# A change to a kernel

A Trainium2 kernel in Tile for eight cores. Each change is traced through the code before it is run; then its result is given, and at the end why.

## The inputs

From the reference program:

~~~python
D_MODEL = 1024
BATCH = 1
SEQ = 256
DEPTH = 2
GRID_W = 64
CTX_LEN = 256
N_EVEN = (DEPTH + 1) // 2
N_ODD = DEPTH // 2
N_MOD = 6
EPS = 1e-6
NEG_BIG = -1e9
LB_MIN = 1e-30
HG_WIDTH = D_MODEL // 2
HG_HEAD_DIM = 128
HG_HEADS = HG_WIDTH // HG_HEAD_DIM
HG_CHUNK = 64
RG_WIDTH = D_MODEL - HG_WIDTH
RG_BLOCKS = 8
RG_BLOCK = RG_WIDTH // RG_BLOCKS
RG_CONV = 4
RG_C = 8.0
EVEN_SPLITS = (HG_WIDTH, HG_WIDTH, HG_WIDTH, HG_WIDTH, HG_WIDTH, RG_WIDTH, RG_WIDTH)
EVEN_IN = 5 * HG_WIDTH + 2 * RG_WIDTH
NA_HEADS = 16
NA_HEAD_DIM = D_MODEL // NA_HEADS
NA_KR = 8
NA_KC = 16
NA_QB = 16
NA_CB = NA_QB + NA_KC
D_FF = 2816
N_EXPERTS = 8
TOP_K = 2
D_FF_EXPERT = 2816
kernel_name = "hybrid_hgrn2_rglru_natten_moe_dit"
~~~

The reference program's inputs, by name, type and shape, before any split over the cores:

~~~text
x: bfloat16 [1, 256, 1024]
c: bfloat16 [1, 1024]
ctx: bfloat16 [1, 256, 1024]
c_ctx: bfloat16 [1024]
w_mod: bfloat16 [2, 1024, 6144]
b_mod: bfloat16 [2, 6144]
norm_mix_g: bfloat16 [2, 1024]
norm_ffn_g: bfloat16 [2, 1024]
ev_w_in: bfloat16 [1, 1024, 3584]
ev_w_out: bfloat16 [1, 1024, 1024]
hg_lb_logits: bfloat16 [1, 2, 512]
hg_onorm_g: bfloat16 [1, 512]
rg_conv_w: bfloat16 [1, 4, 512]
rg_conv_b: bfloat16 [1, 512]
rg_wa: bfloat16 [1, 2, 8, 64, 64]
rg_ba: bfloat16 [1, 2, 512]
rg_wx: bfloat16 [1, 2, 8, 64, 64]
rg_bx: bfloat16 [1, 2, 512]
rg_lambda: bfloat16 [1, 2, 512]
na_w_qkv: bfloat16 [1, 1024, 3072]
na_w_o: bfloat16 [1, 1024, 1024]
na_q_g: bfloat16 [1, 64]
na_k_g: bfloat16 [1, 64]
na_rpb: bfloat16 [1, 16, 15, 31]
ffn_w1: bfloat16 [1, 1024, 2816]
ffn_w3: bfloat16 [1, 1024, 2816]
ffn_w2: bfloat16 [1, 2816, 1024]
moe_router: bfloat16 [1, 1024, 8]
moe_w1: bfloat16 [1, 8, 1024, 2816]
moe_w3: bfloat16 [1, 8, 1024, 2816]
moe_w2: bfloat16 [1, 8, 2816, 1024]
~~~

## The kernel

This version passes the check below. Parts that the changes do not touch are left out, as marked.

~~~python
from contextlib import ExitStack
import ml_dtypes
import numpy as np
import concourse.bass as bass
from concourse import mybir
BF = mybir.dt.bfloat16
F32 = mybir.dt.float32
U32 = mybir.dt.uint32
AF = mybir.ActivationFunctionType
ALU = mybir.AluOpType
AXL = mybir.AxisListType
AX8 = ("core_a", "core_b", "hbm")
EPS = 1e-6
LOG_LB_MIN = float(np.log(1e-30))
LCLAMP = -5.3
GROUPS = [list(range(8))]
DBG = None
LINES = None
def input_shard_spec():
    return {
        "c": (None, AX8),
        "c_ctx": (AX8,),
# ... lines 23 to 39 left out
def _bf(a):
    return np.ascontiguousarray(a).astype(ml_dtypes.bfloat16)
# ... lines 42 to 57 left out
def _static_consts():
    p = np.arange(128)
    ident = np.eye(128)
    ones = np.ones((128, 128))
# ... lines 62 to 69 left out
    iota = np.tile(np.arange(256)[None, :] - 256, (128, 1))
# ... lines 71 to 76 left out
def _gate_consts():
    out = np.zeros((2, 128, 2), np.float32)
    out[0, :, 0] = 0.5
    out[1, :, 0] = 0.7978845608028654
    out[1, :, 1] = 0.044715 * 0.7978845608028654
    return out
NC = 96
def kernel(tc, ins, outs):
# ... lines 85 to 87 left out
        def __init__(self, eng):
            self.eng = eng
# ... lines 90 to 93 left out
            def g(*a, **k):
                inst = f(*a, **k)
                if LINES is not None and getattr(inst, "ins", None) is not None:
                    import sys
                    LINES[inst.ins.name] = sys._getframe(1).f_lineno
                if getattr(inst, "ins", None) is not None:
                    tc.keep_in_program_order(inst)
                return inst
            return g
    V, S, T, G = (Pinned(e) for e in (nc.vector, nc.scalar, nc.tensor, nc.gpsimd))
# ... lines 104 to 112 left out
    def pool(name, **kw):
        return es.enter_context(tc.tile_pool(name=name, bufs=1, **kw))
    def dbg(name, ap):
        if DBG is not None:
            shape = list(ap.shape)
            t = nc.dram_tensor("dbg_" + name, shape, ap.dtype)
            nc.sync.dma_start(out=t[:], in_=ap)
            DBG.append("dbg_" + name)
    ACT_SETS = {0: (AF.Exp, AF.Tanh), 6: (AF.Exp, AF.Ln), 18: (AF.Silu, AF.Tanh)}
    TABLED = (AF.Exp, AF.Ln, AF.Tanh, AF.Silu)
    act_state = {"set": None, "load": None, "used": [], "n": 0}
    def order(after, before):
        tc.add_manual_dep(after.ins, before.ins.name,
                          mybir.DependencyInfo(mybir.DependencyClass.NoSync, mybir.DependencyReason.SCHED_ONLY),
                          reason="program order")
    def act_set(i, after=()):
        act_state["n"] += 1
        inst = S.add_instruction(mybir.InstLoadActFuncSet(
            act_func_set_id=i, name=nc.get_next_instruction_name(), engine=mybir.EngineType.Activation))
        for (u, f) in act_state["used"]:
            if f not in ACT_SETS[i]:
                order(inst, u)
        for u in after:
            order(inst, u)
        if act_state["load"] is not None:
            order(inst, act_state["load"])
        act_state.update(set=i, load=inst, used=[])
    def act(o, i, f, **kw):
        inst = S.activation(o, i, f, **kw)
        if f in TABLED:
            assert f in ACT_SETS[act_state["set"]], (f, act_state["set"])
            order(inst, act_state["load"])
            act_state["used"].append((inst, f))
        return inst
    bulk = []
    def load(o, i, eng=None, lag=2, after=None):
# ... lines 149 to 151 left out
        if len(bulk) >= lag:
            tc.add_manual_dep(
# ... lines 154 to 156 left out
        if after is not None:
            tc.add_manual_dep(
# ... lines 159 to 163 left out
    with es:
        P0 = pool("persist")
        PSP = es.enter_context(tc.tile_pool(name="psum", bufs=6, space=bass.MemoryType.PSUM))
        def ps(dtype=F32, tag="ps"):
            return PSP.tile([128, 512 if dtype == F32 else 1024], dtype, tag=tag, name=tag, bufs=6 if tag == "ps" else 2)
        cs = P0.tile([128, 1408], BF, name="cs")
        ident, ones = cs[:, 0:128], cs[:, 128:256]
# ... lines 171 to 176 left out
        mods = P0.tile([128, 2, 6, 8, 2], F32, name="mods")
        vecT = P0.tile([128, 48], F32, name="vecT")
        bmT = P0.tile([128, 96], F32, name="bmT")
        AB = P0.tile([128, 4, 8, 2], F32, name="AB")
        hres = P0.tile([128, 8, 32], F32, name="hres")
        gres = P0.tile([128, 8, 32], F32, name="gres")
        epst = P0.tile([128, 1], F32, name="epst")
        wqkv = P0.tile([128, 8, 384], BF, name="wqkv")
        rout = P0.tile([128, 8, 8], BF, name="rout")
        bias = P0.tile([128, 2, 2, 256], BF, name="bias")
        mw1a = P0.tile([128, 8, 1408], BF, name="mw1a")
        us1 = [P0.tile([128, 8, 32], BF, name=f"us1_{s}") for s in range(2)]
        rbuf = [P0.tile([128, 8, 8, 32], BF, name=f"rbuf{i}") for i in range(4)]
        flat = [b[:].rearrange("p r k f -> p r (k f)") for b in rbuf]
        r0, r3, r5 = [rbuf[0][:], rbuf[1][:]], [rbuf[2][:], rbuf[3][:]], [rbuf[2][:], rbuf[3][:]]
        r4, r6, r7, r8, r9 = [flat[0], flat[1]], flat[0], flat[1], flat[2], flat[3]
        rA = P0.tile([128, 8, 32], F32, name="rA")
        rB = P0.tile([128, 8, 160], F32, name="rB")
        rG = P0.tile([128, 8, 64], BF, name="rG")
        r7g = P0.tile([128, 8, 1], BF, name="r7g")
        gate = rG[:].rearrange("p r (t f) -> p r t f", t=2)
        r2 = [P0.tile([128, 8, 2, 32], BF, name=f"r2_{s}") for s in range(2)]
        cc = es.enter_context(tc.collective(
            replica_groups=GROUPS,
            shared_outs=[rA[:], rB[:], rG[:], r2[0][:], r2[1][:], r7g[:]] + [b[:] for b in rbuf], sems=22))
        (sA, sB, sG, s20, s21, s00, s01, s30, s31, s40, s41, s50, s51, s60, s61, s7, s7g, s80, s81, s90, s91, s41b) = cc.sems
        s6, s8, s9 = [s60, s61], [s80, s81], [s90, s91]
        s0, s2, s3, s4, s5 = [s00, s01], [s20, s21], [s30, s31], [s40, s41], [s50, s51]
# ... lines 205 to 207 left out
        def rstd_of(pss, n, mean_div, pl, rows=128):
            t = pl.tile([rows, n], F32, tag="rst", name="rst", bufs=2)
            act(t[:], pss, AF.Ln, scale=1.0 / mean_div, bias=epst[0:rows, 0:1])
            r = pl.tile([rows, n], F32, tag="rsd", name="rsd", bufs=2)
            act(r[:], t[:], AF.Exp, scale=-0.5)
            return r
        def norm_first(h, ab, who, pl):
            sq = pl.tile([128, 8, 32], BF, tag=f"nsq{who}", name="nsq")
            act(sq[:], h[:], AF.Square)
            ha = pl.tile([128, 8, 32], F32, tag=f"nha{who}", name="nha")
            V.tensor_tensor(out=ha[:], in0=h[:], in1=AB[:, ab, :, who:who + 1].to_broadcast([128, 8, 32]), op=ALU.mult)
            p = ps()
            for k in range(8):
                T.matmul(p[:, 0:32], lhsT=ones, rhs=sq[:, k, :], start=(k == 0), stop=(k == 7))
            return ha, rstd_of(p[:, 0:32], 32, 1024.0, pl)
        def norm_second(st, ab, who, outs_):
            ha, r = st
            V.tensor_tensor(out=ha[:], in0=ha[:], in1=r[:].unsqueeze(1).to_broadcast([128, 8, 32]), op=ALU.mult)
            shift = mods[:, ab // 2, 0 if ab % 2 == 0 else 3, :, who:who + 1].to_broadcast([128, 8, 32])
            for o in outs_:
                V.tensor_tensor(out=o, in0=ha[:], in1=shift, op=ALU.add)
        def norm_mod(h, ab, who, pl, outs_):
            norm_second(norm_first(h, ab, who, pl), ab, who, outs_)
        def gated_add(h, p, layer, chunk, who, pl):
            t = pl.tile([128, 8, 32], F32, tag=f"gadd{who}", name="gadd")
            V.tensor_tensor(out=t[:], in0=p[:, 0:256].rearrange("p (k f) -> p k f", k=8),
                            in1=mods[:, layer, chunk, :, who:who + 1].to_broadcast([128, 8, 32]), op=ALU.mult)
            V.tensor_tensor(out=h[:], in0=h[:], in1=t[:], op=ALU.add)
        def warm(rhs, n):
            p = ps(tag="rg")
            for _ in range(n):
                T.matmul(p[:, 0:rhs.shape[-1]], lhsT=ident, rhs=rhs, start=True, stop=True)
        def proj_send(dst, terms):
            for q in range(4):
                p = ps()
# ... lines 243 to 250 left out
                else:
                    S.copy(o, i_)
        def sum_parts(r):
            p = ps()
            for i in range(8):
                T.matmul(p[:, 0:256], lhsT=ident, rhs=r[:, i, :], start=(i == 0), stop=(i == 7))
            return p
        es0 = ExitStack()
        B0 = es0.enter_context(tc.tile_pool(name="early", bufs=1, side="right"))
        wout = B0.tile([128, 8, 1024], BF, name="wout")
        f13 = B0.tile([128, 2, 2816], BF, name="f13")
        f1, f3 = (f13[:, i, :].rearrange("p (k f) -> p k f", k=8) for i in range(2))
        f2 = B0.tile([128, 3, 1024], BF, name="f2")
        B2 = es0.enter_context(tc.tile_pool(name="ffn", bufs=1, side="right"))
        res = (gres, hres)
        mst = [{}, {}]
        def merge_sum(s):
            v = r2[s][:].rearrange("p (j e) t f -> p t j e f", e=2)
            m = B2.tile([128, 2, 4, 32], F32, name="m", tag=f"m{s}")
            V.tensor_tensor(out=m[:], in0=v[:, :, :, 0, :], in1=v[:, :, :, 1, :], op=ALU.add)
            sqh = B2.tile([128, 4, 32], BF, name="sqh", tag=f"sqh{s}")
            act(sqh[:], m[:, 0], AF.Square)
            pn = ps()
            for k in range(4):
                T.matmul(pn[:, 0:32], lhsT=ones, rhs=sqh[:, k, :], start=(k == 0), stop=(k == 3))
            mst[s].update(m=m, r=rstd_of(pn[:, 0:32], 32, 512.0, B2))
        def merge_gate(s, part):
            m, r = mst[s]["m"], mst[s]["r"]
            if part == 0:
                mg = B2.tile([128, 8, 32], BF, name="mg", tag=f"mg{s}")
                V.tensor_tensor(out=m[:, 0], in0=m[:, 0], in1=gate[:, 0:4, s, :], op=ALU.mult)
                V.tensor_tensor(out=mg[:, 4:8, :], in0=m[:, 1], in1=gate[:, 4:8, s, :], op=ALU.mult)
                mst[s]["mg"] = mg
                return
            mg = mst[s]["mg"]
            V.tensor_tensor(out=mg[:, 0:4, :], in0=m[:, 0], in1=r[:].unsqueeze(1).to_broadcast([128, 4, 32]), op=ALU.mult)
            p = ps()
            for f in range(8):
# ... lines 289 to 292 left out
        def merge_norm(s):
            gated_add(res[s], mst[s]["p"], 0, 2, 1 - s, B2)
            mst[s]["st"] = norm_first(res[s], 1, 1 - s, B2)
        def merge_send(s):
            us = B2.tile([128, 8, 32], BF, name="us", tag=f"us{s}")
            norm_second(mst[s]["st"], 1, 1 - s, [us[:]])
            inc = cc.remote_dma_broadcast_einops(r3[s], us[:], remote_sem=s3[s], repeat="R p k f -> S p R k f")
            cc.wait_inc(s3[s], inc, acquire=[r3[s]])
        hid = [B2.tile([128, 3, 256], BF, name=f"hid{s}") for s in range(2)]
        wd = (128, 128, 96)
        def ffn_in(s, j):
            w = wd[j]
            p = ps()
            for (o, wt) in ((0, f1), (256, f3)):
                for k in range(8):
                    T.matmul(p[0:w, o:o + 256], lhsT=wt[:, k, 128 * j:128 * j + w], rhs=r3[s][:, :, k, :],
                             start=(k == 0), stop=(k == 7))
            return p
        def ffn_act(s, j, p):
            w = wd[j]
            sl = B2.tile([128, 256], F32, name="sl", tag=f"sl{j % 2}")
            act(sl[0:w, :], p[0:w, 0:256], AF.Silu)
            V.tensor_tensor(out=hid[s][0:w, j, :], in0=sl[0:w, :], in1=p[0:w, 256:512], op=ALU.mult)
        def ffn_out(s):
            ysd = B2.tile([128, 8, 8, 32], BF, name="ysd", tag="ysd")
            proj_send(ysd, lambda f: [(f2[0:wd[j], j, 128 * f:128 * f + 128], hid[s][0:wd[j], j, :]) for j in range(3)])
            inc = cc.remote_dma_broadcast_einops(r4[s], ysd[:].rearrange("p S k f -> p S (k f)"), remote_sem=s4[s],
                                                 rearrange="R p S f -> S p R f")
            cc.wait_inc(s4[s], inc, acquire=[r4[s]])
        def next_send(s, st):
            norm_second(st, 2, 1 - s, [us1[s][:]])
            inc = cc.remote_dma_broadcast_einops(r5[s], us1[s][:], remote_sem=s5[s], repeat="R p k f -> S p R k f")
            cc.wait_inc(s5[s], inc, acquire=[r5[s]])
        D0 = es.enter_context(tc.tile_pool(name="dr", bufs=1, space=bass.MemoryType.DRAM))
        scr = D0.tile([30, 128], BF, name="scr")
        esS = ExitStack()
        B1 = esS.enter_context(tc.tile_pool(name="scan", bufs=1))
        cvec = B1.tile([2, 128], BF, name="cvec")
        wmA = B1.tile([128, 2048], BF, name="wmA")
        win_sb = B1.tile([128, 8, 640], BF, name="win_sb")
        cd = B1.tile([128, 1152], BF, name="cd")
        bm = B1.tile([96, 128], BF, name="bm")
        vec = B1.tile([36, 128], BF, name="vec")
        vec2 = B1.tile([10, 128], BF, name="vec2")
        xo = B1.tile([64, 1024], BF, name="xo")
        wab = B1.tile([128, 2, 128], BF, name="wab")
        rp = B1.tile([30, 128], BF, name="rp")
        gc = B1.tile([128, 2], F32, name="gc")
        halves = "r (a f) -> r a f"
        def dup(ap, rows):
            return bass.AP(ap.tensor, ap.offset, [[64, rows], [0, 2], [1, 64]])
        wi = ins["ev_w_in"][0]
        def wsl(off, n):
            return wi[:, bass.ds(off, n)].rearrange("(k p) f -> p k f", p=128)
        nc.sync.dma_start(out=cvec[0:1, :], in_=ins["c"][:, :])
        nc.sync.dma_start(out=cvec[1:2, :], in_=ins["c_ctx"][:].unsqueeze(0))
        nc.sync.dma_start(out=cs[:, 0:256], in_=cs_d[:, 0:256])
        load(wmA[:], ins["w_mod"][0, :, 0:2048])
        for (o, i) in ((xo[0:32, :], ins["ctx"][0, bass.ds(pid * 32, 32), :]),
# ... lines 352 to 371 left out
        pc = ps(BF, "rg")
        T.transpose(pc[:, 0:2], cvec[:], ident[0:2, 0:2])
        warm(cs[:, 0:256], 6)
        cT = B1.tile([128, 2], F32, name="cT")
        V.tensor_copy(cT[:], pc[:, 0:2])
        cth = B1.tile([128, 2], F32, name="cth")
        act(cth[:], cT[:], AF.Exp, scale=-1.0)
        V.tensor_scalar(out=cth[:], in0=cth[:], scalar1=1.0, scalar2=None, op0=ALU.add)
        V.reciprocal(out=cth[:], in_=cth[:])
        csil = B1.tile([128, 2], BF, name="csil")
        V.tensor_tensor(out=csil[:], in0=cth[:], in1=cT[:], op=ALU.mult)
        ssq = B1.tile([64, 1], F32, name="ssq")
        junk = B1.tile([64, 1024], BF, name="junk")
# ... lines 385 to 388 left out
        mA = B1.tile([128, 32], F32, name="mA")
        mac = V.tensor_copy(mA[:], pA[:, 0:32])
        inc = cc.remote_dma_broadcast_einops(rA[:], mA[:], remote_sem=sA, repeat="R p f -> S p R f")
        cc.wait_inc(sA, inc, acquire=[rA[:]])
        load(win_sb[:, :, 256:384], wsl(1536 + hh * 128, 128), lag=4, after=mac)
        load(win_sb[:, :, 0:128], wsl(hh * 128, 128), lag=4)
# ... lines 395 to 409 left out
        mB = B1.tile([128, 160], F32, name="mB")
        wmr = []
        for q in range(5):
            wmr.append(f13[:, q, 0:2048] if q < 2 else f2[:, 0:2, :].rearrange("p a f -> p (a f)") if q == 2
                       else B1.tile([128, 2048], BF, name=f"wmr{q}")[:])
# ... lines 415 to 427 left out
        V.tensor_scalar(out=xn[:], in0=xo[:], scalar1=rx[:, 0:1], scalar2=None, op0=ALU.mult)
# ... lines 429 to 445 left out
        V.tensor_reduce(out=mflat[:, 0:16, :].rearrange("p a w -> p (a w)"),
                        in_=rA[:].rearrange("p r f -> p f r"), axis=AXL.X, op=ALU.add)
        V.tensor_tensor(out=mflat[:, 0:16, :], in0=mflat[:, 0:16, :],
                        in1=bmT[:, 0:16].unsqueeze(2).to_broadcast([128, 16, 2]), op=ALU.add)
        def make_A(ab, layer, chunk, grow, E=V):
            E.tensor_scalar(out=AB[:, ab], in0=mods[:, layer, chunk], scalar1=1.0, scalar2=None, op0=ALU.add)
            E.tensor_tensor(out=AB[:, ab], in0=AB[:, ab],
                            in1=vecT[:, grow:grow + 8].unsqueeze(2).to_broadcast([128, 8, 2]), op=ALU.mult)
        make_A(0, 0, 1, 0)
        uT = B1.tile([128, 8, 512], BF, name="uT")
        for s in range(2):
            who = 1 - s
            ut = B1.tile([128, 8, 32], F32, name=f"ut{s}")
            uo = B1.tile([128, 8, 32], BF, name=f"uo{s}")
# ... lines 460 to 462 left out
            inc = cc.remote_dma_broadcast_einops(r0[s], uo[:], remote_sem=s0[s], repeat="R p k f -> S p R k f")
            cc.wait_inc(s0[s], inc, acquire=[r0[s]])
        pv2 = ps(BF, "rg")
        T.transpose(pv2[:, 0:10], vec2[:], ident[0:10, 0:10])
        V.tensor_copy(vecT[:, 36:46], pv2[:, 0:10])
        warm(wmA[:, 0:256], 24)
        def gather_u(s):
            for q in range(4):
                V.tensor_copy(uT[:, 2 * q:2 * q + 2, 256 * s:256 * s + 256].rearrange("p k (r f) -> p k r f", f=32),
                              r0[s][:, :, 2 * q:2 * q + 2, :].rearrange("p r k f -> p k r f"))
        dgs = B1.tile([128, 4, 128], BF, name="dgs")
        for i in range(4):
            G.tensor_scalar(out=dgs[:, i, :], in0=ident, scalar1=vecT[:, 36 + i:37 + i], scalar2=None, op0=ALU.mult)
        xpad = B1.tile([128, 2, 260], BF, name="xpad")
        G.memset(xpad[:], 0.0)
        xc = B1.tile([128, 2, 256], BF, name="xc")
        xcf = xc[:].rearrange("p s t -> p (s t)")
        lam = vecT[:, 43:44]
        l1 = B1.tile([128, 8], F32, name="l1")
        ta, ti, aa, tb = (B1.tile([128, 512], F32, name=n) for n in ("ta", "ti", "aa", "tb"))
        hsc = B1.tile([128, 512], BF, name="hsc")
# ... lines 484 to 486 left out
        V.scalar_tensor_tensor(out=l1[:, 1:2], in0=lam, scalar=0.0, in1=l1[:, 0:1], op0=ALU.min, op1=ALU.subtract)
        V.tensor_scalar(out=l1[:, 2:3], in0=l1[:, 1:2], scalar1=4.0, scalar2=None, op0=ALU.mult)
        V.tensor_scalar(out=l1[:, 3:4], in0=l1[:, 1:2], scalar1=-4.0, scalar2=None, op0=ALU.mult)
        V.tensor_scalar(out=l1[:, 4:6], in0=vecT[:, 41:43], scalar1=0.5, scalar2=None, op0=ALU.mult)
        Sst = B1.tile([128, 17, 128], BF, name="Sst")
        V.memset(Sst[:, 0, :], 0.0)
        e2s = [B1.tile([128, 2, 8, 32], BF, name=f"e2s{s}") for s in range(2)]
        ab2 = "p (b a f) -> p a b f"
        def tok(s, a):
            return bass.ds(256 * s + (dz * 128 if a == 0 else 128 - dz * 128), 128)
        class HG:
            pass
        H = [HG(), HG()]
        for s in range(2):
            for (n, w, dt) in (("az", 256, F32), ("zc", 256, F32), ("qc", 256, F32), ("lf", 256, BF), ("nlk", 256, BF),
# ... lines 502 to 504 left out
                setattr(H[s], n, B1.tile([128, w], dt, name=f"{n}{s}"))
        def proj_zv(s):
            for a in range(2):
                o = H[s].Z[:, 0:512].rearrange(ab2, b=2, a=2)[:, a]
                for k in range(8):
                    T.matmul(o, lhsT=uT[:, k, tok(s, a)], rhs=win_sb[:, k, 128:384].rearrange("p (b f) -> p b f", b=2),
                             start=(k == 0), stop=(k == 7))
        def proj_q(s):
            for a in range(2):
                for k in range(8):
                    T.matmul(H[s].Q[:, 128 * a:128 * a + 128], lhsT=uT[:, k, tok(s, a)], rhs=win_sb[:, k, 0:128],
                             start=(k == 0), stop=(k == 7))
        def z_clamp(s):
            h = H[s]
            V.tensor_scalar(out=h.zc[:], in0=h.Z[:, 0:256], scalar1=LOG_LB_MIN, scalar2=None, op0=ALU.max)
        def z_first(s):
            h = H[s]
            act(h.az[:], h.Z[:, 0:256], AF.Abs)
            z_clamp(s)
            act(h.az[:], h.az[:], AF.Exp, scale=-1.0)
        def z_second(s):
            h = H[s]
            act(h.az[:], h.az[:], AF.Ln, bias=1.0)
            z_logs(s)
        def z_logs(s):
            h = H[s]
            V.scalar_tensor_tensor(out=h.lf[:], in0=h.zc[:], scalar=0.0, in1=h.az[:], op0=ALU.min, op1=ALU.subtract)
            V.scalar_tensor_tensor(out=h.nlk[:], in0=h.zc[:], scalar=0.0, in1=h.az[:], op0=ALU.max, op1=ALU.add)
            V.tensor_scalar(out=h.lc[:], in0=h.lf[:], scalar1=LCLAMP, scalar2=None, op0=ALU.max)
        def q_gate(s):
            h = H[s]
            act(h.qc[:], h.qc[:], AF.Exp, scale=-1.0)
            act(h.qc[:], h.qc[:], AF.Ln, bias=1.0)
            act(h.qc[:], h.qc[:], AF.Exp, scale=-1.0)
            V.tensor_tensor(out=h.sq[:], in0=h.Q[:, 0:256], in1=h.qc[:], op=ALU.mult)
# ... lines 540 to 558 left out
        def exps_first(s):
            h = H[s]
            act(h.Kh[:], h.K[:, 0:256], AF.Exp, scale=-1.0)
            S.copy(h.Vb[:], h.K[:, 256:512])
            act(h.eb[:], h.B[:, 0:512], AF.Exp)
        def exps_second(s):
            h = H[s]
            act(h.em[:], h.Q[:, 256:512], AF.Exp)
            act(h.kt[:], h.D[:, 0:512], AF.Exp, scale=-1.0)
        def scaled_q(s):
            h = H[s]
            V.tensor_tensor(out=h.qs[:].rearrange("p (b f) -> p b f", b=2), in0=h.eb[:].rearrange("p (b f) -> p b f", b=2),
                            in1=h.Q[:, 0:256].unsqueeze(1).to_broadcast([128, 2, 256]), op=ALU.mult)
            V.tensor_tensor(out=h.qt[:], in0=h.Q[:, 0:256], in1=h.em[:], op=ALU.mult)
        def updates(s, cs_=(0, 1, 4, 5, 2, 6, 3, 7)):
            h = H[s]
            for c in cs_:
                a, j = c // 4, c % 4
                rw = slice(32 * j, 32 * j + 32)
                T.matmul(h.U[j][:, 128 * a:128 * a + 128], lhsT=h.Kh[rw, 128 * a:128 * a + 128],
                         rhs=h.Vb[rw, 128 * a:128 * a + 128], start=True, stop=True)
        def steps(s, c0, c1):
            h = H[s]
            for c in range(c0, c1):
                g = 8 * s + c
                if g < 15:
                    V.scalar_tensor_tensor(out=Sst[:, g + 1, :], in0=Sst[:, g, :], scalar=h.eb[:, 32 * c + 31:32 * c + 32],
                                           in1=h.U[c % 4][:, 128 * (c // 4):128 * (c // 4) + 128], op0=ALU.mult, op1=ALU.add)
        def pair_products(s):
            h = H[s]
            h.pairs = ps(tag="rg")
            for a in range(2):
                sl = slice(128 * a, 128 * a + 128)
                sx = slice(256 + 128 * a, 384 + 128 * a)
                T.matmul(h.pairs[:, sl], lhsT=h.kt[:, sl], rhs=h.qt[:, sl], start=True, stop=True)
                T.matmul(h.pairs[:, sx], lhsT=h.kt[:, sx], rhs=h.qs[:, sx], start=True, stop=True)
        def pair_masks(s):
            h = H[s]
            V.tensor_tensor(out=h.at[:].rearrange("p (m a f) -> p m a f", m=2, a=2),
                            in0=h.pairs[:, 0:512].rearrange("p (m a f) -> p m a f", m=2, a=2),
                            in1=masks.unsqueeze(2).to_broadcast([128, 2, 2, 128]), op=ALU.mult)
        def head_out(s):
            h = H[s]
            po = ps(tag="rg")
            h.po = po
            for a in range(2):
                sl = slice(128 * a, 128 * a + 128)
                T.matmul(po[:, sl], lhsT=h.at[:, sl], rhs=h.Vb[:, sl], start=True, stop=False)
                T.matmul(po[:, sl], lhsT=h.at[:, 256 + 128 * a:384 + 128 * a], rhs=h.Vb[:, sl], start=False, stop=False)
                for i in range(4):
                    T.matmul(po[32 * i:32 * i + 32, sl], lhsT=h.qs[:, 128 * a + 32 * i:128 * a + 32 * i + 32],
                             rhs=Sst[:, 8 * s + 4 * a + i, :], start=False, stop=True, tile_position=(0, 32 * i))
            S.copy(h.ot[:], po[:, 0:256])
        def head_send(s):
            h = H[s]
            pf = h.po[:, 256:512]
            for i in range(2):
                T.matmul(pf[:, 128 * i:128 * i + 128], lhsT=h.ot[:, tok(0, i)], rhs=Pm, start=True, stop=True)
            S.copy(e2s[s][:, 0].rearrange("p S f -> p (S f)"), pf)
        def exchange2(s):
            inc = cc.remote_dma_broadcast_einops(r2[s][:], e2s[s][:], remote_sem=s2[s],
                                                 rearrange="R p t S f -> S p R t f")
            cc.wait_inc(s2[s], inc, acquire=[r2[s][:]])
        def rg_project():
            pxr = ps(tag="rg")
            for k in range(8):
                T.matmul(pxr[:, 0:512], lhsT=win_sb[:, k, 512:640], rhs=uT[:, k, :], start=(k == 0), stop=(k == 7))
            return pxr
        def rg_conv():
            p = ps(tag="rg")
            for s in range(2):
                for i in range(4):
                    T.matmul(p[:, 256 * s:256 * s + 256], lhsT=dgs[:, i, :], rhs=xpad[:, s, i:i + 256], start=(i == 0),
                             stop=(i == 3))
            return p
        bfl = bias[:].rearrange("p h a (r c) -> p (h a r) c", c=64)
        pgs = B1.tile([128, 512], BF, name="pgs")
        gsend = B1.tile([128, 8, 2, 32], BF, name="gsend")
        rs1 = B1.tile([128, 4, 160], F32, name="rs1")
        ga_ = rs1[:].rearrange("p a f -> p (a f)")[:, 0:512]
        gsc = B1.tile([128, 8], F32, name="gsc")
        V.memset(gsc[:], 0.5)
        V.tensor_scalar(out=gsc[:, 0:4], in0=vecT[:, 32:36], scalar1=0.5, scalar2=None, op0=ALU.mult)
# ... lines 642 to 652 left out
        V.tensor_scalar(out=h0.qc[:], in0=h0.Q[:, 0:256], scalar1=-40.0, scalar2=None, op0=ALU.max)
# ... lines 654 to 663 left out
        V.tensor_scalar(out=xc[0:64], in0=pc2[0:64], scalar1=vecT[0:64, 40:41], scalar2=None, op0=ALU.add)
        V.tensor_scalar(out=xc[64:128], in0=pc2[64:128, :, ::-1], scalar1=vecT[64:128, 40:41], scalar2=None, op0=ALU.add)
        updates(0, (0, 1, 4, 5, 2, 6))
        def gate_in(ks):
            for k in ks:
                T.matmul(pg[:, 0:512], lhsT=win_sb[:, k, 384:512], rhs=uT[:, k, :], start=(k == 0), stop=(k == 7))
# ... lines 670 to 685 left out
        V.tensor_tensor(out=ga_, in0=pgs[:], in1=pgs[:], op=ALU.mult)
        V.tensor_scalar(out=ga_, in0=ga_, scalar1=gc[:, 1:2], scalar2=gc[:, 0:1], op0=ALU.mult, op1=ALU.add)
        V.tensor_tensor(out=ga_, in0=ga_, in1=pgs[:], op=ALU.mult)
# ... lines 689 to 698 left out
        inc = cc.remote_dma_broadcast_einops(rG[:], gsend[:].rearrange("p S t f -> p S (t f)"), remote_sem=sG,
                                             rearrange="R p S f -> S p R f")
        cc.wait_inc(sG, inc, acquire=[rG[:]])
        V.scalar_tensor_tensor(out=tb[:], in0=tb[:], scalar=1.0, in1=ta[:], op0=ALU.add, op1=ALU.mult)
        V.tensor_scalar(out=tb[:], in0=tb[:], scalar1=1e-36, scalar2=0.25, op0=ALU.max, op1=ALU.mult)
# ... lines 704 to 718 left out
        V.tensor_tensor(out=tb[:], in0=tb[:], in1=ti[:], op=ALU.mult)
        V.tensor_tensor_scan(out=hsc[:], data0=aa[:], data1=tb[:], initial=0.0, op0=ALU.mult, op1=ALU.add)
# ... lines 721 to 735 left out
        inc = cc.remote_dma_broadcast_einops(rB[:], mB[:], remote_sem=sB, repeat="R p f -> S p R f")
        cc.wait_inc(sB, inc, acquire=[rB[:]])
        V.tensor_scalar(out=h1.qc[:], in0=h1.Q[:, 0:256], scalar1=-40.0, scalar2=None, op0=ALU.max)
        act(h1.qc[:], h1.qc[:], AF.Exp, scale=-1.0)
# ... lines 740 to 752 left out
        V.tensor_tensor(out=h1.sq[:], in0=h1.Q[:, 0:256], in1=h1.qc[:], op=ALU.mult)
# ... lines 754 to 760 left out
        G.tensor_tensor(out=rs1[:], in0=rB[:, 0:4, :], in1=rB[:, 4:8, :], op=ALU.add)
        G.tensor_tensor(out=rs1[:, 0:2], in0=rs1[:, 0:2], in1=rs1[:, 2:4], op=ALU.add)
        G.tensor_tensor(out=rs1[:, 0], in0=rs1[:, 0], in1=rs1[:, 1], op=ALU.add)
        G.tensor_tensor(out=mflat[:, 16:96, :], in0=rs1[:, 0].rearrange("p (a w) -> p a w", w=2),
                        in1=bmT[:, 16:96].unsqueeze(2).to_broadcast([128, 80, 2]), op=ALU.add)
        make_A(1, 0, 4, 16, G)
        make_A(2, 1, 1, 8, G)
# ... lines 768 to 782 left out
        merge_send(0)
        warm(cs[:, 0:256], 4)
        merge_gate(1, 0)
        merge_gate(1, 1)
        esS.close()
        MID = pool("mid")
        wo = MID.tile([128, 1024], BF, name="wo")
        mw1b = MID.tile([128, 8, 1408], BF, name="mw1b")
        mw3 = MID.tile([128, 8, 2816], BF, name="mw3")
# ... lines 792 to 794 left out
        def load_w3(i, **kw):
            k, q = i // 2, i % 2
            load(mw3[:, k, 1408 * q:1408 * q + 1408],
                 ins["moe_w3"][0, 0, 128 * k:128 * k + 128, 1408 * q:1408 * q + 1408], **kw)
# ... lines 799 to 803 left out
        merge_send(1)
        G.tensor_tensor(out=bfl, in0=bfl, in1=win.unsqueeze(1).to_broadcast([128, 16, 64]), op=ALU.mult)
        G.tensor_tensor(out=bfl, in0=bfl, in1=madd.unsqueeze(1).to_broadcast([128, 16, 64]), op=ALU.add)
        ffp.append(ffn_in(0, 2))
        act_set(18)
        for j in range(3):
            ffn_act(0, j, ffp[j])
        pf0 = ffn_in(1, 0)
        ffn_out(0)
        ffn_act(1, 0, pf0)
        ffn_act(1, 1, ffn_in(1, 1))
        pf2 = ffn_in(1, 2)
        ffn_act(1, 2, pf2)
        act_set(6)
        ffn_out(1)
        pe4 = sum_parts(r4[0])
        gated_add(gres, pe4, 0, 5, 1, B2)
        st = norm_first(gres, 2, 1, B2)
        next_send(0, st)
        pe4 = sum_parts(r4[1])
        warm(cs[:, 0:256], 7)
        gated_add(hres, pe4, 0, 5, 0, B2)
        st = norm_first(hres, 2, 0, B2)
        warm(cs[:, 0:256], 3)
        next_send(1, st)
        es0.close()
        L = pool("late", side="right")
        mw2 = L.tile([128, 22, 1024], BF, name="mw2")
        LX = L
        esA = ExitStack()
        L = esA.enter_context(tc.tile_pool(name="att", bufs=1, side="right"))
        def half(r, h):
            return r.rearrange("p r f -> p (r f)")[:, 1024 * h:1024 * h + 1024].rearrange("p (r f) -> p r f", r=8)
        def proj_half(dst, h, terms):
            pp_ = [ps(), ps()]
            n = len(terms(0))
            for j in range(n):
                for q in range(2):
                    for i in range(2):
                        l, r = terms(4 * h + 2 * q + i)[j]
                        T.matmul(pp_[q][:, 256 * i:256 * i + 256], lhsT=l, rhs=r, start=(i == 0 and j == 0),
                                 stop=(i == 1 and j == n - 1))
            for q in range(2):
                p = pp_[q]
                o = dst[:, :, 2 * q:2 * q + 2, :].rearrange("p S k f -> p k S f")
                i_ = p[:, 0:512].rearrange("p (k S f) -> p k S f", k=2, S=8)
                if q == 0:
                    V.tensor_copy(o, i_)
                else:
                    last = S.copy(o, i_)
            return last
        def send_half(src, r, h, sem):
            inc = cc.remote_dma_broadcast_einops(half(r, h), src[:].rearrange("p S k f -> p S (k f)"), remote_sem=sem,
                                                 rearrange="R p S f -> S p R f")
            cc.wait_inc(sem, inc, acquire=[half(r, h)])
        def sum_half(p, r, h):
            for i in range(8):
                T.matmul(p[:, 128 * h:128 * h + 128], lhsT=ident, rhs=half(r, h)[:, i, :], start=(i == 0), stop=(i == 7))
        def gated_half(hh_, p, layer, chunk, who, pl, h, out_=None):
            ks = slice(4 * h, 4 * h + 4)
            t = pl.tile([128, 4, 32], F32, tag=f"gh{h}", name="gh")
            V.tensor_tensor(out=t[:], in0=p[:, 128 * h:128 * h + 128].rearrange("p (k f) -> p k f", k=4),
                            in1=mods[:, layer, chunk, ks, who:who + 1].to_broadcast([128, 4, 32]), op=ALU.mult)
            V.tensor_tensor(out=(hh_ if out_ is None else out_)[:, ks, :], in0=hh_[:, ks, :], in1=t[:], op=ALU.add)
        sgT = LX.tile([128, 2, 256], BF, name="sgT")
        hT = LX.tile([128, 22, 128], BF, name="hT")
        G.memset(sgT[:, 1, :], 0.0)
        G.memset(hT[:, :, NC:128], 0.0)
        def busy(n):
            warm(cs[:, 0:256], 2 * n)
        qn = L.tile([128, 256], BF, name="qn")
        kn = L.tile([128, 512], BF, name="kn")
        vv = L.tile([128, 4, 128], BF, name="vv")
        qgs = L.tile([128, 1], F32, name="qgs")
        V.tensor_scalar(out=qgs[:], in0=vecT[:, 44:45], scalar1=0.125, scalar2=None, op0=ALU.mult)
        def qk_proj(o, s, j):
            for k in range(8):
                T.matmul(o, lhsT=wqkv[:, k, 128 * j:128 * j + 128], rhs=r5[s][:, :, k, :], start=(k == 0), stop=(k == 7))
        def v_proj(o, s, a):
            for k in range(8):
                for q in range(4):
                    T.matmul(o[32 * q:32 * q + 32, 128 * a:128 * a + 128], lhsT=r5[s][:, 4 * a + q, k, :],
                             rhs=wqkv[:, k, 256:384], start=(k == 0), stop=(k == 7), tile_position=(0, 32 * q))
        hn = {}
        def norm_sq(p, nm):
            hn[nm] = L.tile([128, 256], BF, name="hs" + nm)
            act(hn[nm][:], p, AF.Square)
        def norm_sum(o, nm):
            T.matmul(o, lhsT=b64, rhs=hn[nm][:], start=True, stop=True)
        def norm_rs(o, nm):
            r_ = L.tile([128, 256], F32, name="hr" + nm)
            act(r_[:], o, AF.Ln, scale=1.0 / 64.0, bias=epst[:, 0:1])
            act(r_[:], r_[:], AF.Exp, scale=-0.5)
            hn[nm] = r_
        def norm_mul(o, p, scal, nm):
            V.scalar_tensor_tensor(out=o, in0=p, scalar=scal, in1=hn[nm][:], op0=ALU.mult, op1=ALU.mult)
# ... lines 900 to 909 left out
        HA = [(h, a) for h in range(2) for a in range(2)]
# ... lines 911 to 939 left out
        def soft_max(i):
            mx[i] = L.tile([128, 2], F32, name=f"mx{i[0]}{i[1]}")
            V.reduce_max(out=mx[i][:, 0:1], in_=sc[i][:, 0:512], axis=AXL.X)
            V.tensor_scalar(out=mx[i][:, 1:2], in0=mx[i][:, 0:1], scalar1=-1.0, scalar2=None, op0=ALU.mult)
            pes[i] = L.tile([128, 512], BF, name=f"pe{i[0]}{i[1]}")
            sm[i] = L.tile([128, 2], F32, name=f"sm{i[0]}{i[1]}")
            act(pes[i][:], sc[i][:, 0:512], AF.Exp, bias=mx[i][:, 1:2], accum_out=sm[i][:, 0:1])
        def soft_rec(i):
            V.reciprocal(out=sm[i][:, 1:2], in_=sm[i][:, 0:1])
        def soft_scale(i):
            V.tensor_scalar(out=pes[i][:], in0=pes[i][:], scalar1=sm[i][:, 1:2], scalar2=None, op0=ALU.mult)
        pT, pTs = {}, {}
        def to_keys(i):
            h, a = i
            if a == 0:
                pT[h] = ps(BF)
            for kb in range(4):
                T.transpose(pT[h][:, 256 * kb + 128 * a:256 * kb + 128 * a + 128], pes[i][:, 128 * kb:128 * kb + 128], ident)
        osend = L.tile([128, 256], BF, name="osend")
        for i in HA:
            soft_max(i)
        pTs = [[L.tile([128, 512], BF, name=f"pTs{h}{q}") for q in range(2)] for h in range(2)]
# ... lines 962 to 972 left out
        def values(h):
            for kb in range(4):
                T.matmul(pov[h][hsl[h], 0:256], lhsT=vv[:, kb, hsl[h]], rhs=pTs[h][kb // 2][:, 256 * (kb % 2):256 * (kb % 2) + 256],
                         start=(kb == 0), stop=(kb == 3), tile_position=(0, 64 * h))
# ... lines 977 to 980 left out
        for h in range(2):
            osd = L.tile([128, 8, 4, 32], BF, name=f"osd{h}")
            done = proj_half(osd, h, lambda f: [(wo[:, 128 * f:128 * f + 128], osend[:])])
            send_half(osd, r6, h, s6[h])
        busy(6)
        for i in range(11, 16):
            load_w3(i, lag=3, after=done if i == 11 else None)
        routf = LX.tile([128, 8, 8], F32, name="routf")
        V.tensor_copy(routf[:], rout[:])
        iota8 = LX.tile([128, 8], F32, name="iota8")
        first = LX.tile([128, 1], mybir.dt.int32, name="first")
        V.memset(first[:], 0)
        V.tensor_scalar(out=iota8[:], in0=iota[:, 0:8], scalar1=256.0, scalar2=None, op0=ALU.add)
        pw = ps()
        sq3 = L.tile([128, 8, 32], BF, name="sq3")
        ha3 = L.tile([128, 8, 32], F32, name="ha3")
        pn3 = ps()
        for h in range(2):
            ks = slice(4 * h, 4 * h + 4)
            sum_half(pw, r6, h)
            gated_half(hres, pw, 1, 2, 0, L, h)
            act(sq3[:, ks, :], hres[:, ks, :], AF.Square)
            V.tensor_tensor(out=ha3[:, ks, :], in0=hres[:, ks, :], in1=AB[:, 3, ks, 0:1].to_broadcast([128, 4, 32]), op=ALU.mult)
            busy(2 if h == 0 else 4)
            for k in range(4 * h, 4 * h + 4):
                T.matmul(pn3[:, 0:32], lhsT=ones, rhs=sq3[:, k, :], start=(k == 0), stop=(k == 7))
        busy(6)
        r3n = rstd_of(pn3[:, 0:32], 32, 1024.0, L)
        u3 = LX.tile([128, 8, 32], BF, name="u3")
        u3f = LX.tile([128, 8, 32], F32, name="u3f")
        norm_second((ha3, r3n), 3, 0, [u3[:], u3f[:]])
        def to_token_major(src, dst):
            pe = ps(BF)
            for k in range(8):
                q = k // 2
                T.transpose(pe[32 * q:32 * q + 32, 128 * (k % 2):128 * (k % 2) + 128], src[:, k, :], ident,
                            tile_position=(0, 32 * q))
            V.tensor_copy(dst, pe[:, 0:256])
        utk = LX.tile([128, 256], BF, name="utk")
        to_token_major(u3, utk[:])
        inc = c2.remote_dma_broadcast_einops(r7, utk[:], remote_sem=s7, repeat="R p f -> S p R f")
        esA.close()
        L = es.enter_context(tc.tile_pool(name="moe", bufs=1, side="right"))
        pl = ps()
        for k in range(8):
            for q in range(4):
                T.matmul(pl[32 * q:32 * q + 32, 0:8], lhsT=u3f[:, k, :], rhs=routf[:, k, :], start=(k == 0),
                         stop=(k == 7), tile_position=(0, 32 * q))
        nc.values_load(first[0:1, 0:1], engines=[mybir.EngineType.PE], min_val=0, max_val=256)
        warm(cs[:, 0:32], 44)
        busy(5)
        mx8 = L.tile([128, 8], F32, name="mx8")
        mi8 = L.tile([128, 8], U32, name="mi8")
        mif = L.tile([128, 2], F32, name="mif")
        gw = L.tile([128, 3], F32, name="gw")
        ga = L.tile([128, 2, 8], F32, name="ga")
        gb = L.tile([128, 8], BF, name="gb")
        V.max(out=mx8[:], in_=pl[:, 0:8])
        act(gw[:, 1:2], mx8[:, 0:1], AF.Exp, scale=-1.0, bias=mx8[:, 1:2])
        act_set(18)
        V.max_index(out=mi8[:], in_max=mx8[:], in_values=pl[:, 0:8])
        V.tensor_copy(mif[:], mi8[:, 0:2])
        V.tensor_scalar(out=ga[:, 0, :], in0=iota8[:], scalar1=mif[:, 1:2], scalar2=gw[:, 1:2], op0=ALU.is_equal, op1=ALU.mult)
        V.tensor_scalar(out=gw[:, 0:1], in0=gw[:, 1:2], scalar1=1.0, scalar2=None, op0=ALU.add)
        V.scalar_tensor_tensor(out=ga[:, 1, :], in0=iota8[:], scalar=mif[:, 0:1], in1=ga[:, 0, :], op0=ALU.is_equal, op1=ALU.add)
        V.reciprocal(out=gw[:, 2:3], in_=gw[:, 0:1])
        V.tensor_scalar(out=gb[:], in0=ga[:, 1, :], scalar1=gw[:, 2:3], scalar2=None, op0=ALU.mult)
        inc7 = inc
        inc = c2.remote_dma_broadcast_einops(r7g[:], gb[:].unsqueeze(2), remote_sem=s7g,
                                             rearrange="R p S f -> S p R f")
        c2.wait_inc(s7, inc7, acquire=[r7])
        c2.wait_inc(s7g, inc, acquire=[r7g[:]])
        yb = L.tile([128, 2, 1024], BF, name="yb")
        ge = L.tile([128, 8], F32, name="ge")
        gm = L.tile([128, 8], BF, name="gm")
        pos = L.tile([128, 8], F32, name="pos")
        sel = L.tile([128, 8, 128], BF, name="sel")
        selg = L.tile([32, 8, 128], BF, name="selg")
        cnt = L.tile([128, 1], mybir.dt.int32, name="cnt")
        xg1 = L.tile([128, 8, 128], BF, name="xg1")
        hT1 = wqkv[:].rearrange("p k f -> p (k f)")[:, 0:2816].rearrange("p (f c) -> p f c", c=128)
        xg = L.tile([128, 8, 128], BF, name="xg")
        r7f = r7g[:].rearrange("p r f -> p (r f)")
        got = V.tensor_scalar(out=gm[:], in0=r7f, scalar1=0.0, scalar2=None, op0=ALU.is_gt)
        for q in range(2):
            for f in range(0, 22, 2):
                load(mw2[:, f:f + 2, 512 * q:512 * q + 512], ins["moe_w2"][0, 0, 128 * f:128 * f + 256, 512 * q:512 * q + 512]
                     .rearrange("(a p) f -> p a f", p=128), lag=3, after=got if q + f == 0 else None)
        pp = ps()
        T.matmul(pp[:, 0:8], lhsT=tri, rhs=gm[:], start=True, stop=False)
        for r in range(7):
            T.matmul(pp[:, r + 1:8], lhsT=b32, rhs=gm[:, r:r + 1].to_broadcast([128, 7 - r]), start=False, stop=(r == 6))
        pcn = ps()
        T.matmul(pcn[:, 0:8], lhsT=b32, rhs=gm[:], start=True, stop=True)
        V.scalar_tensor_tensor(out=pos[:], in0=gm[:], scalar=-256.0, in1=pp[:, 0:8], op0=ALU.mult, op1=ALU.add)
        def select(b):
            for r in range(8):
                V.tensor_scalar(out=sel[:, r, :], in0=iota[:, 128 * b:128 * b + 128], scalar1=pos[:, r:r + 1],
                                scalar2=None, op0=ALU.is_equal)
# ... lines 1080 to 1093 left out
        def scatter_weights(b):
            pst = ps(BF)
            for r in range(8):
                T.transpose(pst[:, 32 * r:32 * r + 32], selg[:, r, :], ident[0:32, 0:32])
            V.tensor_copy(sgT[:, b, :], pst[:, 0:256])
        def expert_in(f0, n, c0, c1, tag="ps"):
# ... lines 1100 to 1108 left out
            sl = L.tile([128, 512], F32, name="msl", tag=f"msl{f0 % 2}")
# ... lines 1110 to 1112 left out
        def expert_out(p, q, fs, hT=hT):
            for f in fs:
                T.matmul(p[:], lhsT=hT[:, f, :], rhs=mw2[:, f, 512 * q:512 * q + 512], start=(f == 0), stop=(f == 21))
        def keep(p, b, q):
            V.tensor_copy(yb[:, b, 512 * q:512 * q + 256], p[:, 0:256])
            S.copy(yb[:, b, 512 * q + 256:512 * q + 512], p[:, 256:512])
        WCH = [(0, 512), (512, 512), (1408, 512), (1920, 512), (1024, 384), (2432, 384)]
        def w1_cols(k, c, w):
            return mw1a[:, k, c:c + w] if c < 1408 else mw1b[:, k, c - 1408:c - 1408 + w]
        def wide(chunks, lhs, m, dst):
# ... lines 1123 to 1130 left out
            sl = L.tile([128, 512], F32, name="osl", tag="msl0")
            hd = L.tile([128, 512], BF, name="ohd", tag="ohd")
# ... lines 1133 to 1167 left out
        def scatter(h):
            ysd8 = L.tile([128, 8, 4, 32], BF, name=f"ysd8{h}")
            proj_half(ysd8, h, lambda f: [(yb[:, b, 128 * f:128 * f + 128], sgT[:, b, :]) for b in (1, 0)])
            send_half(ysd8, r8, h, s8[h])
        py = [ps(tag="rg"), ps(tag="rg")]
        expert_out(py[0], 0, range(22))
        pin["on"] = False
        tick = L.tile([1, 2], F32, name="tick")
# ... lines 1176 to 1191 left out
        hb = L.tile([128, 8, 32], BF, name="hb")
        ho = L.tile([128, 256], BF, name="ho")
        pz, pe = ps(), ps(BF)
        ov = out[0].rearrange("(r t) (q f) -> q t r f", t=32, q=4)
        for h in range(2):
# ... lines 1197 to 1204 left out
            inc = c2.remote_dma_broadcast_einops(r9[rows], ho[rows, :], remote_sem=s9[h], repeat="R p f -> S p R f")
            c2.wait_inc(s9[h], inc, acquire=[r9[rows]])
            for q in (2 * h, 2 * h + 1):
                (nc.sync if q % 2 == 0 else nc.scalar).dma_start(out=ov[q], in_=r9[32 * q:32 * q + 32])
        pin["on"] = False
~~~

## The check

Each version is built for the chip and then run in the instruction-level simulator with its race detector on. The run must end, and the outputs must be finite and agree with the reference within bounds. A version can fail by a data race, a semaphore race, a deadlock, NaN or inf, wrong values, a read of memory that it has not written, or a refusal by the build. The simulator fills memory that was never written with NaN and refuses most reads of bytes that still belong to an earlier tile. Tile gives a tile its slot at its first write; tiles of one tag take their slots in the order in which the code first writes them, while other ready work may be reordered; a deadlock over slots is found when the kernel is built.

## Change 1, to the kernel above

~~~diff
--- before.py
+++ after.py
@@ -308,6 +308,39 @@
                     T.matmul(p[0:w, o:o + 256], lhsT=wt[:, k, 128 * j:128 * j + w], rhs=r3[s][:, :, k, :],
                              start=(k == 0), stop=(k == 7))
             return p
+        def half(r, h):
+            return r.rearrange("p r f -> p (r f)")[:, 1024 * h:1024 * h + 1024].rearrange("p (r f) -> p r f", r=8)
+        def proj_half(dst, h, terms):
+            pp_ = [ps(), ps()]
+            n = len(terms(0))
+            for j in range(n):
+                for q in range(2):
+                    for i in range(2):
+                        l, r = terms(4 * h + 2 * q + i)[j]
+                        T.matmul(pp_[q][:, 256 * i:256 * i + 256], lhsT=l, rhs=r, start=(i == 0 and j == 0),
+                                 stop=(i == 1 and j == n - 1))
+            for q in range(2):
+                p = pp_[q]
+                o = dst[:, :, 2 * q:2 * q + 2, :].rearrange("p S k f -> p k S f")
+                i_ = p[:, 0:512].rearrange("p (k S f) -> p k S f", k=2, S=8)
+                if q == 0:
+                    V.tensor_copy(o, i_)
+                else:
+                    last = S.copy(o, i_)
+            return last
+        def send_half(src, r, h, sem):
+            inc = cc.remote_dma_broadcast_einops(half(r, h), src[:].rearrange("p S k f -> p S (k f)"), remote_sem=sem,
+                                                 rearrange="R p S f -> S p R f")
+            cc.wait_inc(sem, inc, acquire=[half(r, h)])
+        def sum_half(p, r, h):
+            for i in range(8):
+                T.matmul(p[:, 128 * h:128 * h + 128], lhsT=ident, rhs=half(r, h)[:, i, :], start=(i == 0), stop=(i == 7))
+        def gated_half(hh_, p, layer, chunk, who, pl, h, out_=None):
+            ks = slice(4 * h, 4 * h + 4)
+            t = pl.tile([128, 4, 32], F32, tag=f"gh{h}", name="gh")
+            V.tensor_tensor(out=t[:], in0=p[:, 128 * h:128 * h + 128].rearrange("p (k f) -> p k f", k=4),
+                            in1=mods[:, layer, chunk, ks, who:who + 1].to_broadcast([128, 4, 32]), op=ALU.mult)
+            V.tensor_tensor(out=(hh_ if out_ is None else out_)[:, ks, :], in0=hh_[:, ks, :], in1=t[:], op=ALU.add)
         def ffn_act(s, j, p):
             w = wd[j]
             sl = B2.tile([128, 256], F32, name="sl", tag=f"sl{j % 2}")
@@ -319,6 +352,11 @@
             inc = cc.remote_dma_broadcast_einops(r4[s], ysd[:].rearrange("p S k f -> p S (k f)"), remote_sem=s4[s],
                                                  rearrange="R p S f -> S p R f")
             cc.wait_inc(s4[s], inc, acquire=[r4[s]])
+        def ffn_out_halves():
+            for h in range(2):
+                ysh = B2.tile([128, 8, 4, 32], BF, name=f"ysh{h}")
+                proj_half(ysh, h, lambda f: [(f2[0:wd[j], j, 128 * f:128 * f + 128], hid[1][0:wd[j], j, :]) for j in range(3)])
+                send_half(ysh, r4[1], h, [s4[1], s41b][h])
         def next_send(s, st):
             norm_second(st, 2, 1 - s, [us1[s][:]])
             inc = cc.remote_dma_broadcast_einops(r5[s], us1[s][:], remote_sem=s5[s], repeat="R p k f -> S p R k f")
@@ -815,15 +853,24 @@
         pf2 = ffn_in(1, 2)
         ffn_act(1, 2, pf2)
         act_set(6)
-        ffn_out(1)
+        ffn_out_halves()
         pe4 = sum_parts(r4[0])
         gated_add(gres, pe4, 0, 5, 1, B2)
         st = norm_first(gres, 2, 1, B2)
         next_send(0, st)
-        pe4 = sum_parts(r4[1])
-        warm(cs[:, 0:256], 7)
-        gated_add(hres, pe4, 0, 5, 0, B2)
-        st = norm_first(hres, 2, 0, B2)
+        pe4, pn4 = ps(), ps()
+        sq4 = B2.tile([128, 8, 32], BF, name="sq4")
+        ha4 = B2.tile([128, 8, 32], F32, name="ha4")
+        for h in range(2):
+            ks = slice(4 * h, 4 * h + 4)
+            sum_half(pe4, r4[1], h)
+            gated_half(hres, pe4, 0, 5, 0, B2, h)
+            act(sq4[:, ks, :], hres[:, ks, :], AF.Square)
+            V.tensor_tensor(out=ha4[:, ks, :], in0=hres[:, ks, :], in1=AB[:, 2, ks, 0:1].to_broadcast([128, 4, 32]), op=ALU.mult)
+            warm(cs[:, 0:256], 4 if h else 3)
+            for k in range(4 * h, 4 * h + 4):
+                T.matmul(pn4[:, 0:32], lhsT=ones, rhs=sq4[:, k, :], start=(k == 0), stop=(k == 7))
+        st = (ha4, rstd_of(pn4[:, 0:32], 32, 1024.0, B2))
         warm(cs[:, 0:256], 3)
         next_send(1, st)
         es0.close()
@@ -832,39 +879,6 @@
         LX = L
         esA = ExitStack()
         L = esA.enter_context(tc.tile_pool(name="att", bufs=1, side="right"))
-        def half(r, h):
-            return r.rearrange("p r f -> p (r f)")[:, 1024 * h:1024 * h + 1024].rearrange("p (r f) -> p r f", r=8)
-        def proj_half(dst, h, terms):
-            pp_ = [ps(), ps()]
-            n = len(terms(0))
-            for j in range(n):
-                for q in range(2):
-                    for i in range(2):
-                        l, r = terms(4 * h + 2 * q + i)[j]
-                        T.matmul(pp_[q][:, 256 * i:256 * i + 256], lhsT=l, rhs=r, start=(i == 0 and j == 0),
-                                 stop=(i == 1 and j == n - 1))
-            for q in range(2):
-                p = pp_[q]
-                o = dst[:, :, 2 * q:2 * q + 2, :].rearrange("p S k f -> p k S f")
-                i_ = p[:, 0:512].rearrange("p (k S f) -> p k S f", k=2, S=8)
-                if q == 0:
-                    V.tensor_copy(o, i_)
-                else:
-                    last = S.copy(o, i_)
-            return last
-        def send_half(src, r, h, sem):
-            inc = cc.remote_dma_broadcast_einops(half(r, h), src[:].rearrange("p S k f -> p S (k f)"), remote_sem=sem,
-                                                 rearrange="R p S f -> S p R f")
-            cc.wait_inc(sem, inc, acquire=[half(r, h)])
-        def sum_half(p, r, h):
-            for i in range(8):
-                T.matmul(p[:, 128 * h:128 * h + 128], lhsT=ident, rhs=half(r, h)[:, i, :], start=(i == 0), stop=(i == 7))
-        def gated_half(hh_, p, layer, chunk, who, pl, h, out_=None):
-            ks = slice(4 * h, 4 * h + 4)
-            t = pl.tile([128, 4, 32], F32, tag=f"gh{h}", name="gh")
-            V.tensor_tensor(out=t[:], in0=p[:, 128 * h:128 * h + 128].rearrange("p (k f) -> p k f", k=4),
-                            in1=mods[:, layer, chunk, ks, who:who + 1].to_broadcast([128, 4, 32]), op=ALU.mult)
-            V.tensor_tensor(out=(hh_ if out_ is None else out_)[:, ks, :], in0=hh_[:, ks, :], in1=t[:], op=ALU.add)
         sgT = LX.tile([128, 2, 256], BF, name="sgT")
         hT = LX.tile([128, 22, 128], BF, name="hT")
         G.memset(sgT[:, 1, :], 0.0)
@@ -1027,7 +1041,7 @@
                 T.matmul(pl[32 * q:32 * q + 32, 0:8], lhsT=u3f[:, k, :], rhs=routf[:, k, :], start=(k == 0),
                          stop=(k == 7), tile_position=(0, 32 * q))
         nc.values_load(first[0:1, 0:1], engines=[mybir.EngineType.PE], min_val=0, max_val=256)
-        warm(cs[:, 0:32], 44)
+        warm(cs[:, 0:32], 36)
         busy(5)
         mx8 = L.tile([128, 8], F32, name="mx8")
         mi8 = L.tile([128, 8], U32, name="mi8")
~~~

### Trace

1. Hunks in order.
- Hunk 1 moves `half`, `proj_half`, `send_half`, `sum_half` and `gated_half` up. Bodies are unchanged.
- Hunk 2 adds `ffn_out_halves`: tiles `ysh0` and `ysh1` in `B2`, halves of `r4[1]`, semaphores `s41` and `s41b`.
- Hunk 3 replaces `ffn_out(1)` and the whole-buffer sum. It adds PSUM tiles `pe4` and `pn4`, SBUF tiles `sq4` and `ha4`, and tags `gh0` and `gh1` in `B2`.
- Hunk 4 deletes the old definitions.
- Hunk 5 cuts `warm(cs[:, 0:32], 44)` to 36.

2. Are the moved names bound before use? `half` closes over nothing. The others use `ps`, `T`, `V`, `S`, `cc`, `ident` and `mods`, all bound earlier. `gated_half` receives its pool as an argument, here `B2`. The later `r6` and `r8` callers still find these functions in scope. This closes.

3. Indices of `proj_half(ysh, h, ...)`. There are n = 3 terms, two PSUM tiles, and f = 4h + 2q + i.
- With h=0, j=0: f = 0, 1 go to bank 0 and f = 2, 3 to bank 1.
- With h=1, j=2: f = 4..7, and rows are 0:96 on both operands.
- `start=(i == 0 and j == 0)` clears the bank once. Columns 256:512 then find clear bits and overwrite, and later j values add. This is the Trainium skill's first idiom for two groups in one bank.
- The copy views `[128, 2, 8, 32]` on both sides, filling all of `ysh` with q = 0 and 1.

4. Do sender and receiver agree on the half? `half(r4[1], h)` takes elements 1024h..1024h+1023 of a 2048-element row, shaped `[128, 8, 128]`. The source `p S (k f)` is also `[128, 8, 128]`. Peer R lands in slot R, and `sum_half` adds slots 0..7 into `p[:, 128h:128h+128]`. `gated_half` unpacks this as four k of 32 tokens, with `ks` = 0..3 and then 4..7. The layout is consistent.

5. Semaphores. The unpacking lists 22 names against `sems=22`, with `s41b` last. The list `[s4[1], s41b][h]` gives each half its own semaphore and its own wait. No other printed line uses `s41b`, so different sends cannot meet one wait.

6. Can a peer overwrite a buffer still being read?
- `rbuf[1]` was `r0[1]`, read by `gather_u(1)`. A peer sends its halves only after `r3[1]` has come from everyone, which follows the `r2` exchange.
- `next_send(1, st)` writes `rbuf[3]`, which is `r3[1]`. Its data needs both halves from every peer, and each peer sends only after its `ffn_in(1, ·)` products.
- `r7` reuses `rbuf[1]`, but it follows the `r5` and `r6` exchanges.

The data chain closes all three.

7. PSUM in the new loop. `sum_half(pe4, ·, 0)` completes columns 0:128. The second `start` clears bits for the bank, not data, and group 0 is already finished. `gated_half` reads the bank between the matmul groups, and Tile orders two engines on one bank. `pn4` runs k = 0..7 as one group, and no other start falls into its bank, because `warm` uses the `rg` tag. Six `ps` slots cover `pe4`, `pn4` and the two earlier sums, which have readers that end.

8. Values. `sq4` and `ha4` are written by halves before use, and `AB[:, 2, ks, 0:1]` matches `norm_first(hres, 2, 0)`. `Square` is not in `TABLED`. `Ln` and `Exp` run under `act_set(6)`. The pair `(ha4, rstd)` is what `norm_second` unpacks.

9. Space. What does `B2` gain? `ysd` stays, because `ffn_out(0)` uses it. `nsq0`, `nha0` and `gadd0` stay, because `merge_norm(1)` uses them. The additions are `ysh` 2 × 2048, `sq4` 512, `ha4` 1024, and `gh` 2 × 512: 6656 bytes per partition. With `MID` open the left side is about 63956 + 69632 and the right side about 60000, which fits.

10. `ffn` opens before `scan`, and both stay open until `esS.close()`. Is `ffn`'s whole extent reserved then? `LX` tiles are added to `late` after `att` opened on top of it. That suggests a pool's size is taken over its whole life. The peak is then during `scan`.
- Persist: cs 2816, mods 768, vecT 192, bmT 384, AB 256, residuals 2048, epst 4, wqkv 6144, rout 128, bias 2048, mw1a 22528, us1 1024, rbuf 16384, rA 1024, rB 5120, rG 1024, r7g 16, r2 2048 = 63956.
- Early: 16384 + 11264 + 6144 = 33792.
- Ffn before: m 2048, sqh 512, mg 1024, rst/rsd 512, us 1024, hid 3072, sl 2048, ysd 4096, nsq 1024, nha 2048, gadd 2048 = 19456.

11. Scan, printed tiles: wmA 4096, win_sb 10240, cd 2304, cvec/bm/vec/vec2/rp 1280, xo 2048, wab 512, junk 2048, mA and mB 768, two `wmr` 8192, ut 2048, uo 1024, uT 8192, dgs 1024, xpad 1040, xc 1024, ta/ti/aa/tb 8192, hsc 1024, Sst 4352, e2s 2048, pgs and gsend 2048, rs1 2560 = 66064. The `H` tiles named in use, taken at 2 bytes where the dtype is left out, come to about 11776 per s, or 23552. That gives 89616 without `xn`, whose tile line is left out (2048 if separate).

12. Totals. Before: 63956 + 33792 + 19456 + 89616 = 206820, or 208868 with `xn`. The Trainium skill's SBUF page gives 224 KiB active less 16 KiB of descriptor scratch, about 208 KiB = 212992. The old version fits. After: 213476, or 215524 with `xn`. Any float32 among `eb` and `em` adds up to 3072 more. Both figures exceed 212992. Borrowing `f13` and `f2` for three `wmr` pieces agrees with a tight scan phase. Left-out lines and the exact reservation rule keep this short of certain.

13. Remaining: 36 warm matmuls instead of 44 write an unread `rg` tile, which changes timing only.

14. Weighing. Dataflow, semaphores and banks all close. The riskiest new access, peers writing `half(r4[1], h)`, is closed by the data chain of step 6 against this core's earlier reads, and for its later reads by `cc.wait_inc(sem, inc, acquire=[half(r, h)])`. The one open fault is the `ffn` growth beside `scan`, met when the build places pools. The forecast is a refusal for space, with real doubt over the unseen tiles and limit.

Verdict before the run: the build refuses it (chance of passing: 45 in 100).

### Result

The version was refused by the build.

~~~text
ValueError: Not enough space for pool "scan" with 91.875 kb per partition, max_allocated=0 in MemoryType.SB. There was 86.84375 kb per partition left
Pool allocated at kernel.py:367
~~~

## Trying a fix

Steps 9 to 12 found it. The message has "scan" wanting 91.875 kb with 86.84375 left: 5152 bytes short. Sharing `ysd`'s slot saves 4096 of the 6656 added; sharing `nsq0` and `nha0` saves 1536. Together, 5632 cover the shortfall and keep both halves.

~~~diff
--- before.py
+++ after.py
@@ -354,8 +354,8 @@
             cc.wait_inc(s4[s], inc, acquire=[r4[s]])
         def ffn_out_halves():
+            ysh = B2.tile([128, 2, 8, 4, 32], BF, name="ysh", tag="ysd")
             for h in range(2):
-                ysh = B2.tile([128, 8, 4, 32], BF, name=f"ysh{h}")
-                proj_half(ysh, h, lambda f: [(f2[0:wd[j], j, 128 * f:128 * f + 128], hid[1][0:wd[j], j, :]) for j in range(3)])
-                send_half(ysh, r4[1], h, [s4[1], s41b][h])
+                proj_half(ysh[:, h], h, lambda f: [(f2[0:wd[j], j, 128 * f:128 * f + 128], hid[1][0:wd[j], j, :]) for j in range(3)])
+                send_half(ysh[:, h], r4[1], h, [s4[1], s41b][h])
         def next_send(s, st):
             norm_second(st, 2, 1 - s, [us1[s][:]])
@@ -860,6 +860,6 @@
         next_send(0, st)
         pe4, pn4 = ps(), ps()
-        sq4 = B2.tile([128, 8, 32], BF, name="sq4")
-        ha4 = B2.tile([128, 8, 32], F32, name="ha4")
+        sq4 = B2.tile([128, 8, 32], BF, name="sq4", tag="nsq0")
+        ha4 = B2.tile([128, 8, 32], F32, name="ha4", tag="nha0")
         for h in range(2):
             ks = slice(4 * h, 4 * h + 4)
~~~

The pool `ffn` shrinks by 5632 bytes, so "scan" should fit with 480 bytes spare; only `gh0` and `gh1` remain as growth. The shared slots wait for `ffn_out(0)`'s send and for `merge_send(1)`'s `norm_second`, both earlier, as before the change, so no slot deadlock should arise. The remaining risks are the thin margin, slicing `ysh[:, h]` again with `src[:]`, and a race that the build error hid. Chance of passing: 86 in 100.

The patched version passed the check.

The run confirms that the pools now fit and that the patched version has no race or deadlock that the check reports; it gives no spare byte count, and the patched version was not run on a chip. The patch cures the fault for the check, keeping both halves. It gives up separate slots: `ysh` waits for `ffn_out(0)`'s send. The forecast's wait on "`norm_second`" holds for `nha0`; `nsq0` waits for the matmuls in `norm_first`.

## Why change 1 failed

A tile that adds a new tag to a pool, or enlarges an existing tag's slot, takes space from another pool of the same memory space that is open beside it, even if the tile is first written after the other pool has closed. The new tiles and tags add 6656 bytes to "ffn", where only 1504 were spare. This follows from the message together with the pool order: "ffn" opens before "scan" and closes only at `es0.close()`, while `ysh`, `sq4` and `ha4` are written after `esS.close()`. Before the change, the work in their place reused existing tags in "ffn" and so added nothing.

On a chip. The build refuses this version, so no program exists and nothing reaches a chip.

The trace in hindsight. Steps 9, 10 and 12 decided it, and they hold.

Step 10 rested on a guess about how a pool's extent is reserved; the result bears it out. Steps 11 and 12 rested on left-out lines, among them the `H` dtypes and `xn`. Step 11 also omitted the small printed tiles `gc`, `cT`, `cth`, `csil`, `ssq`, `l1` and `gsc`, 96 bytes before any padding. Its sum of 89616 was a floor, and the size of "scan" in the message is 94080 bytes, which is 4464 more. The doubt whether the old total left room is settled too: it did, narrowly. The patched version showed no second fault, in line with steps 2 to 8, which closed the dataflow, semaphores and banks.

To carry over. When a change adds tiles under new tags to a pool, add their bytes to the total at every point where that pool is open together with others, even if they are first written after the others close. Check whether an existing tag of at least their size, whose earlier tile is no longer needed, can hold them.
